# A change to a kernel

A Trainium2 kernel in raw Bass. Each change is traced through the code before it is run; then its result is given, and at the end why.

## The inputs

From the reference program:

~~~python
D_MODEL = 1024
BATCH = 1
SEQ = 512
DEPTH = 1
HEAD_DIM = 128
HEADS_PER_GROUP = 4
DILATION_GROUPS = ((128, 1), (512, 4), (2048, 16))
N_GROUPS = 3
ATT_WIDTH = HEADS_PER_GROUP * HEAD_DIM
QKV_WIDTH = N_GROUPS * ATT_WIDTH
BAND_BLOCK = 128
LRU_WIDTH = D_MODEL
LRU_BLOCKS = 16
LRU_BLOCK_DIM = LRU_WIDTH // LRU_BLOCKS
CONV_WIDTH = 4
LRU_C = 8.0
N_BRANCHES = 2
NORM_EPS = 1e-6
NEG_INF = -1e30
SPLIT_SIZES = (QKV_WIDTH, QKV_WIDTH, QKV_WIDTH, ATT_WIDTH, LRU_WIDTH, LRU_WIDTH, N_BRANCHES * D_MODEL)
IN_WIDTH = 3 * QKV_WIDTH + ATT_WIDTH + 2 * LRU_WIDTH + N_BRANCHES * D_MODEL
DEPTH_2 = 2
GRID_W = 64
CTX_LEN = 256
D_MIX = D_MODEL
N_MIXERS = 4
GROUP_W = D_MIX // N_MIXERS
N_PARTS = 10
D_IN = N_PARTS * GROUP_W
CONV_A_K = 31
DIFF_HEADS = 4
DIFF_DQK = GROUP_W // (2 * DIFF_HEADS)
DIFF_DV = 2 * DIFF_DQK
ROPE_HALF = DIFF_DQK // 2
ROPE_BASE = 10000.0
Q_BLOCK = 128
CHUNK = 128
SG_GROUPS = 4
SG_DIM = GROUP_W // SG_GROUPS
CONV_D_K = 3
D_FF = 4 * D_MODEL
def setup_inputs(seed=0):
    out = dict(first_inputs(seed))
    for name, value in second_inputs(seed + 1).items():
        if name != "x":
            out[name + "_2"] = value
    return out
def setup_inputs(seed=0):
    import zlib
    import numpy as np
    out = dict(_drawn_inputs(seed))
    spreads = {}
    factors = {'b_mod': 3.873,
     'g_pre': 3.011,
     'conv_b': 6.335,
     'b_rg': 60.387,
     'b_ig': 48.782,
     'g_post': 3.747,
     'conv_a_b_2': 8.0,
     'ln_a_g_2': 7.551,
     'ln_a_b_2': 64.0,
     'lam_q1_2': 4.619,
     'lam_k1_2': 6.512,
     'lam_q2_2': 8.0,
     'lam_k2_2': 8.0,
     'subln_g_2': 7.421,
     'sg_ln_g_2': 8.0,
     'sg_ln_b_2': 64.0,
     'sg_b_2': 7.877,
     'norm2_g_2': 4.059}
    for name, (base, spread) in spreads.items():
        noise = np.random.default_rng([zlib.crc32(name.encode()), seed]).standard_normal(out[name].shape)
        drawn = base * np.exp(spread * noise) if base else spread * noise
        out[name] = __import__('jax').numpy.asarray(drawn.astype(out[name].dtype))
    for name, factor in factors.items():
        out[name] = (out[name] * factor).astype(out[name].dtype)
    return out
~~~

## The kernel

This version passes the check below. Parts that the changes do not touch are left out, as marked.

~~~python
import math
from contextlib import ExitStack
import numpy as np
import concourse.bass as bass
from concourse import mybir
F32 = mybir.dt.float32
F32R = mybir.dt.float32r
ACT = mybir.ActivationFunctionType
ALU = mybir.AluOpType
AX_X = mybir.AxisListType.X
P = 128
D = 1024
KT = D // P
T = 512
TC = 256
DH = 128
EPS = 1e-6
TX = T + TC
NEG = -1e30
CW = 256
WF = KT * CW
L2 = 2
GW = 256
TAPS_A = 31
FF = 4096
NFB = FF // D
XPA = TX + 60
XPD = TX + 4
# ... lines 29 to 35 stand in the diff
C_GL = C_U + N_U
C_MRG = C_GL + N_GL
C_PA = C_MRG + N_MRG
C_PB = C_PA + N_PA
C_WO = C_PB + N_PB
QK_AT, V_AT, G_AT = (0, 7, 14, 17), (3, 10), (6, 13)
C_L = C_WO + N_WO
N_WIN, N_WOUT, N_FF = 10, 4, 8 * NFB
N_L = N_WIN + N_WOUT + N_FF
N_CHUNKS = C_L + L2 * N_L
M1, M2 = 3 * KT, 6 * KT
N_MV = M1 + L2 * M2
MV_RING = 3
W_RING = 3
N_FIRST = 3
def w_place(n):
    return n if n < 5 else n % W_RING
def mv_tile(t):
    return t // 2 + (0 if t % 2 else KT) if t < 2 * KT else t
def mv_slots():
    slots, t = {}, 2 * KT
    def take(n, count):
        nonlocal t
        slots[n] = range(t, t + count)
        t += count
    for n in range(N_FIRST, C_U):
        take(n, 3 if n in (14, 15) else 2)
# ... lines 63 to 69 left out
    for b in range(NFB):
        for m_ in range(8):
            take(C_L + N_WIN + N_WOUT + 8 * b + m_, 2 if m_ < 4 else 1)
# ... lines 73 to 120 left out
        self.nc, self.base = nc, ceil32(base)
    def at(self, name, shape, kb, dt=F32):
# ... lines 123 to 129 left out
        self.eng, self.sem, self.n = eng, sem, 0
# ... lines 131 to 139 left out
class Side:
    def __init__(self, sem, name, w, st, bc, sd, rs, nt):
# ... lines 142 to 146 left out
        self.scaled, self.high, self.shifted, self.low = (
            sem(f"{name}_{x}") for x in ("scaled", "high", "shifted", "low"))
def tile(ap, i):
    return ap[:, bass.ds(i, 1), :].rearrange("p o t -> p (o t)")
def build(nc, wst, mst, cbt, vec, xrs, xin, cin, gst, cst, msk, rop, row, sgw, sgb, out):
    with ExitStack() as ctx:
        m = Map(nc, nc.sbuf_base)
        def sem(name):
            return ctx.enter_context(nc.semaphore(name))
# ... lines 156 to 165 left out
        cT = m.at("cT", [P, KT, TC], 76)
# ... lines 167 to 199 left out
        banks = ctx.enter_context(nc.psum_tensor("banks", [P, 8, 512], F32))
        acc = banks[:, 0:4, :].rearrange("p (c b) t -> p c (b t)", c=2)
        aux = banks[:, 4:8, :]
        flat = banks[:].rearrange("p a b -> p (a b)")
        ctx_acc = banks[:, 1, :].rearrange("p (c t) -> p c t", c=2)
# ... lines 205 to 212 left out
        def own_bank(n, c):
            if n in (2, 3):
                return aux[:, 2 * c + n - 2, :]
            return acc[:, c, T * (n % 2):T * (n % 2) + T]
# ... lines 217 to 228 left out
        vb = [m.at(f"vb{b}", [P, 3, 4, 2 * P], kb) for b, kb in enumerate((152, 188))]
# ... lines 230 to 239 left out
        ntc = m.at("ntc", [P, 3, TC], 204.84375)
        nsq1 = m.at("nsq1", [P, KT, TC], 152)
        hch = m.at("hch", [P, KT, TC], 128, F32R)
        hcl = m.at("hcl", [P, KT, TC], 136, F32R)
# ... lines 244 to 246 left out
        nsqc = m.at("nsqc", [P, KT, TC], 160)
        nsqm = m.at("nsqm", [P, KT, TC], 136)
# ... lines 249 to 261 left out
        dconv = m.at("dconv", [P, 2, XPD - 2], 174.8125)
# ... lines 263 to 276 left out
        fch = m.at("fch", [P, KT, TC], 176, F32R)
        fcl = m.at("fcl", [P, KT, TC], 184, F32R)
# ... lines 279 to 291 left out
        acc_ready = [sem(f"acc_ready{c}") for c in range(2)]
        acc_free = [sem(f"acc_free{c}") for c in range(2)]
# ... lines 294 to 299 left out
        x_kept, x_again = sem("x_kept"), sem("x_again")
        stacked = [sem(f"stacked{b}") for b in range(2)]
        x_back = [sem(f"x_back{b}") for b in range(2)]
        SX = Side(sem, "x_norm", T, aux[:, 3, 0:4], aux[:, 1, 0:T], sdx, rsx, ntx)
        SC = Side(sem, "c_norm", TC, aux[:, 0, 0:2], aux[:, 2, 0:TC], sdq, rsq, ntc)
        eps_set, coefs = sem("eps_set"), sem("coefs")
        ctx_part, x_part, ctx_free, x_free = (sem(x) for x in ("ctx_part", "x_part", "ctx_free", "x_free"))
        u_tap0, u_done = sem("u_tap0"), sem("u_done")
        g_loaded = [sem(f"g_loaded{s}") for s in range(2)]
        lru_ps, lru_ri, lru_ta, lru_z, lru_sq, lru_out, lru_hi, lru_lo = (
            sem(f"lru_{x}") for x in ("ps", "ri", "ta", "z", "sq", "out", "hi", "lo"))
        lru_e, lru_sp = sem("lru_e"), sem("lru_sp")
        at_s, at_m, at_nm, at_e, at_p, at_t, at_pt, at_o, at_out = (
            sem(f"at_{x}") for x in ("s", "m", "nm", "e", "p", "t", "pt", "o", "out"))
        ath_done, atl_done = sem("ath_done"), sem("atl_done")
        pa_ready, pa_free = sem("pa_ready"), sem("pa_free")
        mix_done, mxh_done, mxl_done = sem("mix_done"), sem("mxh_done"), sem("mxl_done")
        x_done, post_scaled = sem("x_done"), sem("post_scaled")
        ld_ctx, ld_vec = sem("ld_ctx"), sem("ld_vec")
        ld_sg = sem("ld_sg")
        ld_rope, ld_rows = ([sem(f"ld_{x}{l}") for l in range(L2)] for x in ("rope", "rows"))
        lam_s, lam_e = sem("lam_s"), sem("lam_e")
        glu, cx_zero, conv_step = sem("glu"), sem("cx_zero"), sem("conv_step")
        rot, roped = sem("rot"), sem("roped")
        m_mean, m_cen, m_sq, m_st, m_sd, m_rs, m_bc, m_t, m_fin, gelus = (
            sem(f"ln_{x}") for x in ("mean", "cen", "sq", "st", "sd", "rs", "bc", "t", "fin", "gelu"))
        sv_cen, sv_squared, sv_root = (sem(f"sv_{x}") for x in ("cen", "squared", "root"))
# ... lines 327 to 333 stand in the diff
        sg_added = sem("sg_added")
        f_hi, f_sq, f_lo = (sem(f"ff_{x}") for x in ("hi", "sq", "lo"))
        qk_hi, qk_lo = sem("qk_hi"), sem("qk_lo")
        stored = sem("stored")
        n_pre, n_post = Norm(SX, True), Norm(SX, False)
        n_mix, n_ff, c_mix, c_ff = [], [], [], []
        for l in range(L2):
            n_mix.append(Norm(SX, True))
            n_ff.append(Norm(SX, True))
            c_mix.append(Norm(SC, True))
            if l == 0:
                c_ff.append(Norm(SC, True))
        n_fin = Norm(SX, False)
        block = ctx.enter_context(nc.Block())
        def attend(pe, g):
            def scores(u):
                h, r = u // 4, u % 4
                rows_ = slice(r * P, (r + 1) * P)
                qk = qkb[h % 2]
                if r == 0:
                    for c in range(2):
                        pe.wait_ge(acc_free[c], QK_AT[h] + 3)
                pe.wait_ge(at_m, u)
                pe.matmul(at_sc[:, 0:T], qk[:, 0, rows_], qk[:, 3, :], start=True, stop=True)
                for i in (1, 2):
                    o = T + (i - 1) * P
                    last = pe.matmul(at_sc[:, o:o + P], qk[:, i, rows_], qk[:, 3 + i, rows_], start=True, stop=True)
# ... lines 361 to 417 left out
        def layer(pe, l, gemm, norm_sums, norm_spread, wait_low, weights, step):
            X, XC = [(hxh, hxl, 0, T)], [(hxh, hxl, 0, T), (hch, hcl, T, TC)]
            base = C_L + l * N_L
            own = XC if l == 0 else X
# ... lines 422 to 430 left out
            def by_token(n, s, blocks, place, at):
                wh, wl = (w.rearrange("p (k f) -> p k f", k=KT) for w in (whi[s][:], wlo[n % W_RING][:]))
                for i, b in enumerate(blocks):
# ... lines 434 to 440 left out
            def scores(v):
# ... lines 442 to 457 left out
                else:
                    for e in range(2):
                        for i in range(2):
                            o = TC * (2 * e + i)
                            last = pe.matmul(score[:, o:o + TC], st[:, i, (4 + e) * P:(5 + e) * P], st[:, 2 + i, T:TX],
# ... lines 463 to 526 left out
            def fill(g):
                for v in range(p.units):
                    if g == p.scores(v):
                        scores(v)
                    if g == p.values(v):
                        values(v)
                    if g == p.turned(v):
                        turn(v)
                if g == p.mean:
                    means()
                if g == p.sums:
                    variances()
                if g == p.spread:
                    spread()
                if g == p.mix:
                    s_mixed()
            for j in range(5):
                rhs = XC if j in (3, 4) or l == 0 and j > 1 else X
                if j == 0:
                    gemm(base, 0, rhs, first=(l == 0), ready=lambda k: wait_low(SX, n_mix[l], k),
                         between={(0, 5): lambda: norm_sums(SC, c_mix[1], nsqm)} if l else {})
                elif j == 1 and l:
                    gemm(base + 1, 1, rhs, between={(0, 1): lambda: norm_spread(SC, c_mix[1])})
                elif j == 3:
                    wait_low(SC, c_mix[l], KT - 1)
                    gemm(base + 3, 1, rhs, between={(0, 3): lambda: rotated(0, base + 2)})
                elif j == 4:
                    weights(base + 4)
                    for c in range(2):
                        pe.wait_ge(acc_free[c], base + 4)
                        by_token(base + 4, 0, (3 * c, 3 * c + 1, 3 * c + 2),
                                 lambda b: acc[:, c, CW * (b - 3 * c):CW * (b - 3 * c) + CW],
                                 lambda i: rotated(1, base + 3) if (c, i) == (0, 3) else None).then_inc(acc_ready[c], 1)
                else:
                    gemm(base + j, j % 2, rhs)
            for j in range(5, N_WIN):
                n = base + j
                weights(n)
                if j == 5:
                    per = 3 if l == 0 else 2
                    def at(i):
                        if (c, i) == (0, 2 * per):
                            pe.wait_ge(acc_free[1], n)
                        if i % per == 0:
                            fill(8 * c + i // per)
                    for c in range(2):
                        pe.wait_ge(acc_free[c], n)
                        by_token(n, 1, (2 * c, 2 * c + 1, 4 + c)[:per],
                                 lambda b: acc[:, c, CW * (b % 2):CW * (b % 2) + CW] if b < 4 else ctx_acc[:, b - 4, :],
# ... lines 576 to 588 stand in the diff
            def o_turned(c):
                pe.wait_ge(o_n, 2 * l + c + 1)
                pe.wait_ge(q_on, u0 + p.units)
                for j in range(nj):
# ... lines 593 to 600 stand in the diff
            C = XC[1:]
            if l == 0:
                weights(n)
                for c in range(2):
                    pe.wait_ge(acc_free[c], n)
                    for k in range(KT):
                        last = step(n, 1, k, c, C)
                    last.then_inc(ctx_part, 1)
                for c in range(2):
                    for k in range(KT):
                        if (c, k) == (0, 4):
                            norm_sums(SC, c_ff[0], nsqc)
                        if (c, k) == (1, 0):
                            norm_spread(SC, c_ff[0])
                        last = step(n, 1, k, c, X)
                    last.then_inc(acc_ready[c], 1)
                n += 1
                weights(n)
                for k in range(KT):
                    if k == 4:
                        norm_sums(SX, n_ff[0], nsq2)
                    wait_low(SC, c_ff[0], k)
                    for c in range(2):
                        if k == 0:
                            pe.wait_ge(ctx_free, c + 1)
                        step(n, 0, k, c, C)
                norm_spread(SX, n_ff[0])
                for k in range(KT):
                    wait_low(SX, n_ff[0], k)
                    for c in range(2):
                        if k == 0:
                            pe.wait_ge(acc_free[c], n)
                        last = step(n, 0, k, c, X)
                        if k == KT - 1:
                            last.then_inc(acc_ready[c], 1)
            else:
                gemm(n, 1, own)
                norm_sums(SX, n_ff[l], nsq2)
                norm_spread(SX, n_ff[l])
                gemm(n + 1, 0, own, ready=lambda k: wait_low(SX, n_ff[l], k))
            base += N_WOUT
            hid = [(fxh, fxl, 0, T), (fch, fcl, T, TC)] if l == 0 else [(fxh, fxl, 0, T)]
            for b in range(0, NFB):
                for kind in range(2):
                    for i in range(4):
# ... lines 646 to 648 left out
                        if l == 0 and n == base + N_FF - 1:
                            weights(n)
                            for c in range(2):
                                pe.wait_ge(acc_free[c], n)
                                for k in range(KT):
                                    last = step(n, 1, k, c, hid[:1])
                                last.then_inc(x_part, 1)
                            for c in range(2):
                                for k in range(KT):
                                    if (c, k) == (1, 0):
                                        norm_sums(SX, n_mix[1], nsq3, 1)
                                    last = step(n, 1, k, c, hid[1:])
                                last.then_inc(acc_ready[c], 1)
# ... lines 662 to 666 left out
                        gemm(n, i % 2, hid if kind else own, ready=ready)
        def layer_act(act, l, split, norm_square, norm_root, norm_high, mod_shift):
            base = C_L + l * N_L
            two = l == 0
            wx = TX if two else T
# ... lines 672 to 676 left out
            def high(b):
                w = TX if two or b else T
                act.wait_ge(roped, 4 * l + 2 * b + 2)
                act.activation(qk_h[b][:, :, 0:w], qk[b][:, :, 0:w], ACT.Copy).then_inc(qk_hi, 1)
            for j, (dst, func) in enumerate(((av, ACT.Copy), (sigt, ACT.Sigmoid), (qk[0], ACT.Copy),
# ... lines 682 to 684 left out
                wj = TX if two or j in (3, 4) else T
                if j > 2:
                    high(j - 3)
                for c in range(2):
                    act.wait_ge(acc_ready[c], n + 1)
                    if j == 2 and two:
                        act.activation(dst[:, c, 0:T], acc[:, c, 0:T], func)
                        ins = act.activation(dst[:, c, T:TX], acc[:, c, T:TX], func, scale=QSCALE)
                    elif j == 1 and two:
                        act.activation(dst[:, c, 0:T], acc[:, c, 0:T], func)
                        ins = act.activation(dst[:, c, T:TX], acc[:, c, TX:TX + TC], func)
                    else:
                        ins = act.activation(dst[:, c, 0:wj], acc[:, c, 0:wj], func)
# ... lines 698 to 705 left out
            def evict(j, c):
                n = base + j
                if j == 5:
                    act.wait_ge(qk_kept[0], 32 * (l + 1))
                    act.wait_ge(stacked[0], 16 * stacks_in(l, 0))
                    act.wait_ge(acc_ready[c], n + 1)
                    if two and c:
                        act.activation(svn[:, 4:6, :], ctx_acc, ACT.Copy).then_inc(ctx_out, 1)
                    act.activation(svn[:, 2 * c:2 * c + 2, :].rearrange("p b f -> p (b f)"), acc[:, c, 0:T], ACT.Copy
                                   ).then_inc(acc_free[c], 1)
                elif j < 8:
# ... lines 717 to 722 left out
                    act.wait_ge(acc_ready[c], n + 1)
                    if two and c:
                        oc = T + (3 if j == 7 else 0)
                        act.activation(dst[:, :, oc:oc + TC], ctx_acc, ACT.Copy).then_inc(ctx_out, 1)
                    act.activation(dst[:, c, o:o + T], acc[:, c, 0:T], ACT.Copy).then_inc(acc_free[c], 1)
# ... lines 728 to 730 left out
            def upto(g):
                while done[0] + 8 < g and done[0] < 80:
                    done[0] += 8
                    evict(5 + (done[0] - 8) // 16, (done[0] - 8) // 8 % 2)
            def exp(v, part):
                upto(p.scores(v))
# ... lines 737 to 741 left out
                pv, w = prob[:, v % 2, :, :], (TX if v % p.per < 4 else TC)
# ... lines 743 to 745 left out
                else:
                    for e in range(2):
                        o = 2 * e + part
                        ins = act.activation(pv[:, part, TC * e:TC * e + TC], score[:, o * TC:o * TC + TC], ACT.Exp,
# ... lines 750 to 752 left out
            def scaled(v):
                upto(p.values(v))
                h, j, z = v // p.per, v % p.per, 4 * (v % 2)
                act.wait_ge(q_o, u0 + v + 1)
                for e in range(1 if j < 4 else 2):
                    ins = act.activation(onat[:, j + e, 64 * h:64 * h + 64], vals[:, 64 * e:64 * e + 64], ACT.Identity,
                                         scale=drs[:, z + 2 * e:z + 2 * e + 1])
                ins.then_inc(q_on, 1)
            def out(v):
                upto(p.turned(v))
                w = TX if v % p.per < 4 else 2 * TC
# ... lines 764 to 767 left out
            def square_o(c):
                act.wait_ge(q_on, u0 + p.units * (c + 1) // 2)
                act.activation(osq[:, 0:nj, :], onat[:, 0:nj, c * P:(c + 1) * P], ACT.Square).then_inc(o_sq, 1)
# ... lines 771 to 775 left out
            def run(v0, v1):
                for part in range(2):
                    exp(v0, part)
                for v in range(v0, v1):
                    if v + 1 < v1:
                        exp(v + 1, 0)
                    if v > v0:
                        scaled(v - 1)
# ... lines 784 to 788 left out
            scaled(p.cut - 1)
            act.wait_ge(acc_free[1], base + 7)
            for j in range(nj):
                ins = act.activation(svn[:, j, :], svn[:, j, :], ACT.Gelu_apprx_tanh, accum_out=sv_sum[:, j:j + 1])
            ins.then_inc(gelus, 1)
            act.activation(ug[:, :, 0:wx], ug[:, :, 0:wx], ACT.Gelu_apprx_tanh).then_inc(gelus, 1)
            upto(p.mean)
            act.wait_ge(m_cen, l + 1)
            act.activation(sqm[:, :, 0:wx], yca[:, :, 0:wx], ACT.Square).then_inc(m_sq, 1)
            act.wait_ge(sv_cen, l + 1)
            for j in range(nj):
                ins = act.activation(svq[:, j, :], svn[:, j, :], ACT.Square, accum_out=sv_sq[:, j:j + 1])
            ins.then_inc(sv_squared, 1)
            square_o(0)
            act.wait_ge(sv_squared, l + 1)
            act.activation(sv_sd[:, 0:nj], sv_sq[:, 0:nj], ACT.Sqrt, bias=epsc, scale=1.0 / GW).then_inc(sv_root, 1)
            upto(p.sums)
            act.wait_ge(m_st, l + 1)
            act.activation(lnd[:, 0:nj], ps_st[:, 0:nj], ACT.Sqrt, bias=epsc, scale=1.0 / GW).then_inc(m_sd, 1)
            root_o(0)
            upto(p.spread)
            def affine(c, src, func, g, b):
                act.activation(src[:, c, 0:wx], src[:, c, 0:wx], func, bias=vcol(b, c, 1), scale=vcol(g, c, 1)
                               ).then_inc(m_fin, 1)
            for c in range(2):
                act.wait_ge(m_t, 2 * l + c + 1)
                affine(c, yca, ACT.Silu, f"lag{l}", f"lab{l}")
            upto(p.mix)
            run(p.cut, p.units)
            upto(89)
# ... lines 819 to 824 stand in the diff
                elif k in (6, 7):
                    act.wait_ge(acc_free[1], base + N_WIN)
                    x, xc = dconv[:, c, 0:T], dconv[:, c, T + 2:T + 2 + TC]
                elif k in (0, 1):
                    act.wait_ge(m_fin, 2 * l + 2)
                    x, xc = yca[:, c, 0:T], yca[:, c, T:TX]
                else:
                    act.wait_ge(o_t, 2 * l + c + 1)
                    x, xc = y_att[c][:, 0:T], y_att[c][:, T:TX]
                ins = act.activation(hxh[:, k, :], x, ACT.Copy)
# ... lines 835 to 849 stand in the diff
                scaled(last)
# ... lines 851 to 859 stand in the diff
                for c in range(2):
                    act.wait_ge(acc_free[c], n + 1)
                    norm_square(SX, xT, nsq2, 2 * j + c)
                    if two:
                        norm_square(SC, cT, nsqc, 2 * j + c)
                split(n + 2)
            n = base + N_WOUT - 1
            act.wait_ge(coefs, 2 * l + 2)
            if two:
                for c in range(2):
                    act.wait_ge(ctx_free, c + 1)
                    norm_square(SC, cT, nsqc, KT - 2 + c)
                norm_root(SC, c_ff[0])
                act.wait_ge(acc_free[0], n + 1)
                norm_square(SX, xT, nsq2, KT - 2)
                for k in range(KT):
                    if k == 5:
                        act.wait_ge(acc_free[1], n + 1)
                        norm_square(SX, xT, nsq2, KT - 1)
                    norm_high(SC, c_ff[0], hch, k, mod_shift(1, k, 1))
            else:
                for c in range(2):
                    act.wait_ge(acc_free[c], n + 1)
                    norm_square(SX, xT, nsq2, KT - 2 + c)
            norm_root(SX, n_ff[l])
            for k in range(KT):
                norm_high(SX, n_ff[l], hxh, k, mod_shift(1, k, 0))
            split(n + 2)
            base += N_WOUT
            def ff(b, end=False):
                for i in range(2):
                    for s in range(2):
                        n = 8 * b + (base + 2 * i + s)
                        for c in range(2):
                            t = 4 * i + 2 * s + c
                            f0 = KT * b + (KT * NFB * l + t)
                            act.wait_ge(acc_ready[c], n + 1)
                            act.wait_ge(f_sq, f0 + 1)
                            act.activation(relu[:, c, 0:wx], acc[:, c, 0:wx], ACT.Relu).then_inc(acc_free[c], 1)
                            act.wait_ge(acc_free[c], n + 1)
                            ins = act.activation(fxh[:, t, :], relu[:, c, 0:T], ACT.Square)
                            if two:
# ... lines 902 to 904 left out
                for i in range(4):
                    if end and i < 3:
                        for c in range(2):
                            act.wait_ge(acc_free[c], 8 * b + base + 4 + i + 1)
                            norm_square(SX, xT, (nsq3, nsqf)[l], 2 * i + c)
                            if two:
# ... lines 911 to 936 left out
        def layer_dve(dve, link, l, split, norm_inverse, norm_scale, modulate, modulation, coefficients):
            base = C_L + l * N_L
            two = l == 0
            wx = TX if two else T
# ... lines 941 to 949 left out
            wc = XPA - 30 if two else T
            p = PLAN[l]
            u0 = p.u0
            for o, w in ((0, 15), (T + 15, 30), (TX + 45, 15))[:3 if two else 2]:
# ... lines 954 to 966 left out
            def low(b):
                w = TX if two or b else T
# ... lines 969 to 985 left out
            for j in range(5):
                n = base + j
                if j == 1:
# ... lines 989 to 992 left out
                    for c in range(2):
                        dve.wait_ge(acc_free[c], n + 1)
                        for o, d, w in ((0, 15, T), (T, T + 45, TC))[:2 if two else 1]:
# ... lines 996 to 1001 left out
                if j == 2:
                    conv(13 if two else 11)
                if j > 2:
                    rotate(j - 3)
                    if j == 4:
                        split(n + 1)
                    low(j - 3)
                    conv((7, 9)[j - 3] if two else 11)
                if j != 3:
                    split(n + 2)
            def cx_pads():
                dve.wait_ge(stacked[0], 16 * stacks_in(l, 0))
                for b in range(2):
                    dve.wait_ge(qk_kept[b], 32 * (l + 1))
                for o, w in ((0, 1), (T + 1, 2), (TX + 3, 1))[:3 if two else 2]:
                    ins = dve.memset(cx[:, :, o:o + w], 0.0)
                ins.then_inc(cx_zero, 1)
            def evict(j, c):
                n = base + j
                if j == 5 and c:
                    cx_pads()
                if j == 8:
                    dve.wait_ge(acc_free[1], n)
                    dve.wait_ge(acc_ready[c], n + 1)
                    if two and c:
                        dve.tensor_tensor(cx[:, :, T + 3:T + 3 + TC], ctx_acc, cx[:, :, T + 3:T + 3 + TC], ALU.mult
                                          ).then_inc(ctx_out, 1)
                    dve.tensor_tensor(cx[:, c, 1:1 + T], acc[:, c, 0:T], cx[:, c, 1:1 + T], ALU.mult
                                      ).then_inc(acc_free[c], 1)
                if j == 9:
                    dve.wait_ge(d_taps, 2 * l + 2)
                    dve.wait_ge(acc_ready[c], n + 1)
                    ins = dve.tensor_tensor(dconv[:, c, 0:T], acc[:, c, 0:T], dconv[:, c, 0:T], ALU.mult)
                    if two and c:
                        ins = dve.tensor_tensor(dconv[:, :, T + 2:T + 2 + TC], ctx_acc, dconv[:, :, T + 2:T + 2 + TC],
                                                ALU.mult)
                    ins.then_inc(acc_free[c], 1)
                if c and j < 8:
                    due[0] = n + 2
            due = [None]
            def weights_due():
                if due[0] is not None:
                    split(due[0])
                due[0] = None
            def short_conv():
                wd = XPD - 2 if two else T
                dve.wait_ge(acc_free[1], base + 9)
                for tap in range(3):
                    for c in range(2):
                        w = vcol(f"cdw{l}", 3 * c + tap, 1)
                        if tap == 0:
                            ins = dve.tensor_scalar(dconv[:, c, 0:wd], cx[:, c, 0:wd], w, None, ALU.mult)
                        else:
                            dve.wait_ge(d_step, 4 * l + 2 * (tap - 1) + c + 1)
                            ins = dve.scalar_tensor_tensor(dconv[:, c, 0:wd], cx[:, c, tap:tap + wd], w,
                                                           dconv[:, c, 0:wd], ALU.mult, ALU.add)
                        ins.then_inc(d_step if tap < 2 else d_taps, 1)
            done = [0]
            def upto(g):
                while done[0] + 8 < g and done[0] < 80:
                    done[0] += 8
                    evict(5 + (done[0] - 8) // 16, (done[0] - 8) // 8 % 2)
            def maxima(v):
                upto(p.scores(v))
                z = 4 * (v % 2)
                dve.wait_ge(q_s, u0 + v + 1)
                if v % p.per < 4:
                    dve.tensor_reduce(dnm[:, z:z + 2], score.rearrange("p (i k) -> p i k", i=2), AX_X, ALU.max,
                                      negate=True).then_inc(q_m, 1)
                else:
                    dve.tensor_reduce(dnm[:, z:z + 4], score[:, 0:4 * TC].rearrange("p (i k) -> p i k", i=4), AX_X,
                                      ALU.max, negate=True).then_inc(q_m, 1)
            def combine(v):
# ... lines 1075 to 1082 left out
                for e in range(2 if ctx_ else 1):
                    o, w = (TC * e, TC) if ctx_ else (0, TX)
# ... lines 1085 to 1105 left out
            def run(v0, v1, more=0, late=()):
                maxima(v0)
                for v in range(v0, v1):
                    if v + 1 < v1:
                        maxima(v + 1)
                    weights_due()
# ... lines 1112 to 1120 left out
            upto(p.mean)
            dve.wait_ge(m_mean, l + 1)
            for c in range(2):
                for o, so, w in ((0, 0, T), (T, T + 30, TC))[:2 if two else 1]:
# ... lines 1125 to 1131 left out
            dve.tensor_tensor(svn[:, 0:nj, :], svn[:, 0:nj, :], by_row(sv_mean), ALU.subtract).then_inc(sv_cen, 1)
            weights_due()
            sub_sums(0)
            dve.wait_ge(sv_root, l + 1)
            link(dve.reciprocal(sv_rs[:, 0:nj], sv_sd[:, 0:nj]))
            dve.tensor_tensor(snat[:, 0:nj, :], svn[:, 0:nj, :], by_row(sv_rs), ALU.mult).then_inc(s_nat, 1)
            upto(p.sums)
            weights_due()
            dve.wait_ge(m_sd, l + 1)
            dve.reciprocal(lnr[:, 0:nj], lnd[:, 0:nj]).then_inc(m_rs, 1)
            upto(p.spread)
            dve.wait_ge(m_bc, l + 1)
            for c in range(2):
                dve.tensor_tensor(yca[:, c, 0:wx], yca[:, c, 0:wx], score[:, 0:wx], ALU.mult).then_inc(m_t, 1)
            upto(p.mix)
            weights_due()
            dve.wait_ge(gelus, 2 * l + 2)
            for i, (c, ps) in enumerate(((1, score), (0, turned))):
                dve.wait_ge(s_mix, 2 * l + i + 1)
                if i:
                    dve.wait_ge(s_out, 2 * l + 1)
                dve.wait_ge(sg_bias, 2 * l + 2)
                dve.scalar_tensor_tensor(tmp[:, 0:wx].rearrange("p (j q) -> p j q", q=P),
                                         ps[:, 0:wx].rearrange("p (j q) -> p j q", q=P), vcol(f"sgg{l}", c, 1),
                                         bsg[:, c:c + 1, :].to_broadcast([P, nj, P]), ALU.mult, ALU.add
                                         ).then_inc(sg_added, 1)
                dve.wait_ge(sg_added, 2 * l + i + 1)
# ... lines 1159 to 1166 stand in the diff
                src = {4: ug, 6: dconv, 0: yca}.get(k - c)
                x = src[:, c, 0:T] if src is not None else y_att[c][:, 0:T]
                o = T + 2 if src is dconv else T
                xc = src[:, c, o:o + TC] if src is not None else y_att[c][:, T:TX]
                dve.wait_ge(y_hi, KT * l + i + 1)
                ins = dve.tensor_tensor(hxl[:, k, :], x, hxh[:, k, :].bitcast(F32), ALU.subtract)
# ... lines 1173 to 1186 stand in the diff
                    g0 = mod2_0 + 2 * (3 * KT * part + 2 * KT) + z
                    x_ = tile(dst, t)
                    ins = dve.scalar_tensor_tensor(x_, acc[:, c, o:o + w], small[:, bass.ds(2 * t + g0, 1)], x_,
                                                   ALU.mult, ALU.add)
                ins.then_inc(done, 1)
            both = (0, 1) if two else (0,)
            base += N_WIN
            dve.wait_ge(x_back[0], 16 * (l + 1))
            dve.wait_ge(x_back[1], 32 + 16 * l)
            for j in range(N_WOUT - 1):
                n = base + j
                for c in range(2):
                    dve.wait_ge(acc_ready[c], n + 1)
                    residual(2 * j + c, c, 0, both, acc_free[c])
                split(n + 2)
            n = base + N_WOUT - 1
            def last_x(c):
                dve.wait_ge(acc_ready[c], n + 1)
                residual(KT - 2 + c, c, 0, (0,), acc_free[c])
            if two:
                for c in range(2):
                    dve.wait_ge(ctx_part, c + 1)
                    residual(KT - 2 + c, c, 0, (1,), ctx_free)
                norm_inverse(SC, c_ff[0])
                last_x(0)
                modulate(SC, c_ff[0], cT, hch, hcl, 1, 1, late={5: lambda: last_x(1)})
            else:
# ... lines 1214 to 1222 left out
            def ff(b, end=False):
                for i in range(2):
                    for s in range(2):
                        n = 8 * b + (base + 2 * i + s)
                        for c in range(2):
# ... lines 1228 to 1235 left out
                            if two:
# ... lines 1237 to 1241 left out
                for i in range(4):
                    n = 8 * b + (base + 4 + i)
                    if end and two and i == 3:
# ... lines 1245 to 1248 left out
                        for c in range(2):
                            dve.wait_ge(acc_ready[c], n + 1)
# ... lines 1251 to 1258 left out
                    for c in range(2):
                        dve.wait_ge(acc_ready[c], n + 1)
                        residual(2 * i + c, c, 1, both, acc_free[c])
                    if not (end and (not two and i > 1)):
                        split(n + 2)
                    ff_modulation(b, 4 + i)
                    if end and two and i == 2:
# ... lines 1266 to 1270 left out
        def _(sync):
# ... lines 1272 to 1275 left out
            def load_w(n):
                sync.wait_ge(acc_ready[1], n - W_RING + 1)
# ... lines 1278 to 1294 left out
            sync.wait_ge(acc_ready[1], N_FIRST)
# ... lines 1296 to 1307 left out
            def keep_qk(l, b):
                w = TX if l == 0 or b else T
                if b == 0:
                    sync.wait_ge(x_kept, 16 * (l + 1))
                    sync.wait_ge(SX.low, KT * (n_mix[l].m + 1))
                    sync.wait_ge(SC.scaled, KT * (c_mix[l].m + 1))
                for part, src in enumerate((qk_h[b], qk_l[b])):
# ... lines 1315 to 1322 left out
            def load_stack(l, h):
# ... lines 1324 to 1330 left out
                for b, parts in enumerate(STACKED):
                    w = TX if l == 0 or b else T
                    for i, part in enumerate(parts):
# ... lines 1334 to 1343 left out
            for n in range(N_CHUNKS):
                if n == C_L + N_WIN + N_WOUT:
# ... lines 1346 to 1348 left out
                if n == C_PB:
                    sync.wait_ge(acc_ready[1], C_PB)
# ... lines 1351 to 1371 left out
        def _(pool):
# ... lines 1373 to 1388 left out
            pool.wait_ge(acc_ready[1], C_PB)
# ... lines 1390 to 1416 left out
        def _(pe):
            def gemm(n, s, rhs, first=False, ready=None, between={}, order=tuple(range(KT)), at=None, fill=None):
                weights(n)
                steps = [(k, c) for k in order for c in range(2)] if ready else \
                    [(k, c) for c in range(2) for k in order]
                for k, c in steps:
                    if (c, k) in between:
                        between[c, k]()
                    if fill:
                        fill(n, KT * c + k)
                    if k == order[0] and not first:
# ... lines 1428 to 1430 left out
                    last = step(n, s, k, c, rhs, order, at and (lambda r: at(n, c)))
                    if k == order[-1]:
                        last.then_inc(acc_ready[c], 1)
# ... lines 1434 to 1454 left out
            def step(n, s, k, c, rhs, order=(0, KT - 1), at=None):
                wh = whi[s][:].rearrange("p (k c f) -> p k c f", k=KT, f=P)
                wl = wlo[w_place(n)][:].rearrange("p (k c f) -> p k c f", k=KT, f=P)
                for w, part in ((wh, 0), (wh, 1), (wl, 0)):
                    for r in rhs:
                        o = at(r) if at else acc[:, c, r[2]:r[2] + r[3]]
                        last = pe.matmul(o, w[:, k, c, :], r[part][:, k, :],
                                         start=(k == order[0] and w is wh and part == 0),
                                         stop=(k == order[-1] and w is wl))
                return last
            HX = [(hxh, hxl, 0, T)]
            def fill(n, i):
                attend(pe, 16 * (n - FILLED) + i)
            def gemm_by_token(n, s):
                weights(n)
                wh, wl = (w.rearrange("p (k f) -> p k f", k=KT) for w in (whi[s], wlo[w_place(n)]))
                for c in range(2):
                    if n > N_FIRST:
                        pe.wait_ge(acc_free[c], n - 3 if n < 6 else n - 1)
                    for i in range(2):
                        o = own_bank(n, c)[:, CW * i:CW * i + CW]
                        b = slice(P * (2 * c + i), P * (2 * c + i) + P)
                        for k in range(KT):
                            if k % 2 == 0:
                                fill(n, KT * c + 4 * i + k // 2)
# ... lines 1480 to 1482 left out
                    last.then_inc(acc_ready[c], 1)
# ... lines 1484 to 1486 left out
            for k in range(KT):
                pe.wait_ge(first_lo, k + 1)
                wait_low(SX, n_pre, k)
                for n in range(N_FIRST):
                    for c in range(2):
                        last = step(n, n, k, c, HX, at=lambda r: own_bank(n, c))
                        if k == KT - 1:
                            last.then_inc(acc_ready[c], 1)
            for n in range(N_FIRST, C_MRG):
# ... lines 1496 to 1498 left out
                else:
                    gemm(n, s, HX, at=own_bank, fill=fill)
# ... lines 1501 to 1510 left out
            for j in range(N_PA):
# ... lines 1512 to 1515 left out
                for c in range(4):
# ... lines 1517 to 1527 left out
                    last.then_inc(pa_ready if c < 2 else acc_ready[c % 2], 1)
# ... lines 1529 to 1534 left out
            gemm(C_WO + 2, 0, HX, between={(0, 4): lambda: norm_sums(SC, c_mix[0], nsq1),
# ... lines 1536 to 1540 left out
            for c in range(2):
                pe.wait_ge(acc_free[c], C_L)
                for k in range(KT):
                    wait_low(SC, c_mix[0], k)
                    step(C_L, 0, k, c, [(*hc, T, TC)])
# ... lines 1546 to 1548 left out
            for c in range(2):
                for k in range(KT):
                    step(C_L + 1, 1, k, c, [(*hc, T + TC, TC)])
            norm_sums(SX, n_mix[0], nsq2)
            norm_spread(SX, n_mix[0])
            for l in range(L2):
                layer(pe, l, gemm, norm_sums, norm_spread, wait_low, weights, step)
# ... lines 1556 to 1558 left out
        def _(act):
# ... lines 1560 to 1562 left out
            def split(n):
# ... lines 1564 to 1567 left out
                if n > N_FIRST:
                    act.wait_ge(acc_ready[1], n - 1 if n > 5 else n - 3)
# ... lines 1570 to 1575 left out
            def norm_high(d, q, hi, k, shift):
                act.wait_ge(d.scaled, KT * q.m + k + 1)
# ... lines 1578 to 1614 left out
            def evict(n, c):
                act.wait_ge(acc_ready[c], n + 1)
# ... lines 1617 to 1625 left out
            def u_out(n, c):
                t = 2 * (n - C_U) + c
                act.wait_ge(acc_ready[c], n + 1)
# ... lines 1629 to 1654 left out
            for n in range(C_GL, C_MRG):
                for c in range(2):
                    act.wait_ge(acc_ready[c], n + 1)
# ... lines 1658 to 1661 left out
            def merged(j):
                for c in range(2):
                    act.wait_ge(acc_ready[c], C_MRG + j + 1)
                    act.activation(tile(gates, 2 * j + c), own_bank(C_MRG + j, c), ACT.Sigmoid).then_inc(acc_free[c], 1)
                split(C_MRG + j + 2)
            for j in range(N_MRG):
# ... lines 1668 to 1670 left out
                for g, (dst, b) in enumerate(((r_, "b_rg"), (i_, "b_ig"))):
# ... lines 1672 to 1689 left out
            for j in range(N_WO):
                n = C_WO + j
                for c in range(2):
                    act.wait_ge(acc_ready[c], n + 1)
                    act.activation(in_order(nsq[:, 2 * j + c, :]), by_residue(acc[:, c, 0:T]), ACT.Square
# ... lines 1695 to 1719 left out
        def _(dve):
# ... lines 1721 to 1747 left out
            def norm_scale(d, q, src, k, scale):
# ... lines 1749 to 1752 left out
                dve.scalar_tensor_tensor(d.nt[:, k % 3, :], src[:, k, :], scale, d.bc, ALU.mult, ALU.mult
                                         ).then_inc(d.scaled, 1)
# ... lines 1755 to 1769 left out
            def coefficients(l):
                link(dve.tensor_tensor(mod2, mvc[:], vcol(f"ada_b{l}"), ALU.add))
                for i, g in enumerate(("n1g", "n2g")):
# ... lines 1773 to 1833 left out
            for n in range(N_FIRST, C_GL):
# ... lines 1835 to 1841 left out
                for i in range(16):
                    attend_dve(dve, link, 16 * (n - FILLED) + i)
                    for k, t in enumerate(MV_SLOTS.get(n, ())):
# ... lines 1845 to 1876 left out
            for j in range(N_PA):
                for c in range(4):
                    t = 4 * j + c
                    dve.wait_ge(pa_ready if c < 2 else acc_ready[c % 2], 2 * j + c + 1 if c < 2 else C_PA + j + 1)
# ... lines 1881 to 1887 left out
            for j in range(N_PB):
                n = C_PB + j
                for c in range(2):
                    t = 2 * j + c
                    dve.wait_ge(acc_ready[c], n + 1)
# ... lines 1893 to 1902 left out
            for j in range(N_WO):
                n = C_WO + j
                for c in range(2):
                    dve.wait_ge(SX.squared, KT * n_post.i + 2 * j + c + 1)
                    dve.tensor_copy(in_order(o32[:, 2 * j + c, :]), by_residue(acc[:, c, 0:T])).then_inc(acc_free[c], 1)
# ... lines 1908 to 1944 left out
def layout(inp):
# ... lines 1946 to 1997 left out
    c = np.reshape(inp["ctx_2"][0].T, (KT, P, TC)).transpose(1, 0, 2)
# ... lines 1999 to 2045 left out
~~~

## The check

Each version is built for the chip and then run in the instruction-level simulator with its race detector on. The run must end, and the outputs must be finite and agree with the reference within bounds. A version can fail by a data race, a semaphore race, a deadlock, NaN or inf, wrong values, a read of memory that it has not written, or a refusal by the build. The simulator fills memory that was never written with NaN and refuses most reads of bytes that still belong to an earlier tile.

## Change 1, to the kernel above

~~~diff
--- before.py
+++ after.py
@@ -29,7 +29,7 @@
 CONV_STEPS = 2 * TAPS_A
 QSCALE = 32 ** -0.5
 W_IN_ORDER = (0, 1, 2, 3, 4, 6, 5, 8, 9, 7)
-Y_ORDER = (4, 5, 6, 7, 0, 1, 2, 3)
+Y_ORDER = (4, 5, 0, 1, 6, 7, 2, 3)
 N_ATT, N_U, N_GL, N_MRG, N_PA, N_PB, N_WO = 20, 4, 4, 8, 2, 4, 4
 C_ATT = 0
 C_U = C_ATT + N_ATT
@@ -327,7 +327,7 @@
         s_nat, s_mix, s_out, sg_bias = (sem(x) for x in ("sg_nat", "sg_mix", "sg_out", "sg_bias"))
         pads, d_step, d_taps = sem("pads"), sem("d_step"), sem("d_taps")
         y_hi, y_lo = sem("y_hi"), sem("y_lo")
-        ctx_out = sem("ctx_out")
+        ctx_out, hx_free = sem("ctx_out"), sem("hx_free")
         q_s, q_m, q_e, q_w, q_t, q_pt, q_o, q_on = (
             sem(f"diff_{x}") for x in ("s", "m", "e", "w", "t", "pt", "o", "on"))
         o_sq, o_var, o_sd, o_n, o_t = (sem(f"sub_{x}") for x in ("sq", "var", "sd", "n", "t"))
@@ -576,13 +576,17 @@
                                  at).then_inc(acc_ready[c], 1)
                     continue
                 for c in range(2):
-                    for k in range(KT):
-                        fill(16 * (j - 5) + 8 * c + k)
-                        if k == 0:
+                    tail = j == N_WIN - 1 and c == 1
+                    order = Y_ORDER if tail else tuple(range(KT))
+                    for i, k in enumerate(order):
+                        fill(16 * (j - 5) + 8 * c + i)
+                        if i == 0:
                             pe.wait_ge(acc_free[c], n)
-                        if k == 0 and c == 0 and l == 0:
+                        if i == 0 and c == 0 and l == 0:
                             pe.wait_ge(ctx_out, j - 5)
-                        last = step(n, j % 2, k, c, own, at=lambda r: ctx_acc[:, c, :] if r[2] else acc[:, c, 0:T])
+                        last = step(n, j % 2, k, c, own, order, lambda r: ctx_acc[:, c, :] if r[2] else acc[:, c, 0:T])
+                        if tail and i < 4:
+                            last.then_inc(hx_free, 1)
                     last.then_inc(acc_ready[c], 1)
             for g in range(80, 90):
                 fill(g)
@@ -593,8 +597,10 @@
                     last = pe.transpose(y_att[c][:, j * P:(j + 1) * P], onat[:, j, c * P:(c + 1) * P], ident)
                 last.then_inc(o_t, 1)
             base += N_WIN
+            if l == 0:
+                pe.wait_ge(ctx_out, 5)
             gemm(base, 0, own, ready=lambda k: pe.wait_ge(y_lo, KT * l + Y_ORDER.index(k) + 1),
-                 between={(0, 0): lambda: o_turned(0), (0, 2): lambda: o_turned(1)}, order=Y_ORDER)
+                 between={(0, 7): lambda: o_turned(0), (0, 2): lambda: o_turned(1)}, order=Y_ORDER)
             for j in range(1, N_WOUT - 1):
                 gemm(base + j, j % 2, own)
             n = base + N_WOUT - 1
@@ -819,6 +825,10 @@
             def y_high(i):
                 k = Y_ORDER[i]
                 c = k % 2
+                if i < 4:
+                    act.wait_ge(hx_free, 4 * l + i + 1)
+                else:
+                    act.wait_ge(acc_ready[1], base + N_WIN)
                 if k in (4, 5):
                     act.wait_ge(s_out, 2 * l + 2)
                     x, xc = ug[:, c, 0:T], ug[:, c, T:TX]
@@ -835,15 +845,14 @@
                 if two:
                     ins = act.activation(hch[:, k, :], xc, ACT.Copy)
                 ins.then_inc(y_hi, 1)
-            act.wait_ge(acc_ready[1], base + N_WIN)
             last = p.units - 1
-            if not two:
-                scaled(last)
-                square_o(1)
             y_high(0)
             y_high(1)
             if two:
                 out(last)
+            else:
+                scaled(last)
+                square_o(1)
             y_high(2)
             y_high(3)
             if two:
@@ -851,9 +860,10 @@
                 square_o(1)
             y_high(4)
             root_o(1)
-            for i in range(5, KT):
-                y_high(i)
+            y_high(5)
             split(base + N_WIN + 1)
+            y_high(6)
+            y_high(7)
             base += N_WIN
             for j in range(N_WOUT - 1):
                 n = base + j
@@ -1159,8 +1169,7 @@
                 dve.tensor_tensor(ug[:, c, 0:wx], tmp[:, 0:wx], ug[:, c, 0:wx], ALU.mult).then_inc(s_out, 1)
             run(p.cut, p.units, late={p.cut: short_conv, p.cut + 1: lambda: split(base + N_WIN),
                                          p.cut + 2: lambda: sub_norm(0)})
-            upto(89)
-            weights_due()
+            upto(80)
             def y_low(i):
                 k = Y_ORDER[i]
                 c = k % 2
@@ -1173,14 +1182,18 @@
                 if two:
                     ins = dve.tensor_tensor(hcl[:, k, :], xc, hch[:, k, :].bitcast(F32), ALU.subtract)
                 ins.then_inc(y_lo, 1)
-            for i in range(4):
-                y_low(i)
+            y_low(0)
+            y_low(1)
+            upto(89)
+            y_low(2)
+            y_low(3)
             sub_sums(1)
             y_low(4)
             sub_norm(1)
-            for i in range(5, KT):
-                y_low(i)
+            y_low(5)
             split(base + N_WIN + 1)
+            y_low(6)
+            y_low(7)
             def residual(t, c, part, segs, done):
                 for z in segs:
                     dst, o, w = ((xT, 0, T), (cT, T, TC))[z]
~~~

### Trace

**Step 1. The hunks in order.**
- `Y_ORDER` becomes (4, 5, 0, 1, 6, 7, 2, 3). It indexes tiles of hxh, hxl, hch and hcl.
- A new semaphore `hx_free` is created beside `ctx_out`.
- The last in-projection chunk (j = 9, c = 1) runs its k steps in `Y_ORDER`. It increments `hx_free` after each of its first four steps.
- Before the first out-projection `gemm(base, 0, own, ...)`, layer 0 gains `pe.wait_ge(ctx_out, 5)`. `o_turned(0)` moves from key (0, 0) to key (0, 7).
- `y_high` gains a wait on `hx_free` (i < 4) or on `acc_ready[1]` (i ≥ 4). The single earlier `acc_ready[1]` wait goes, and `scaled(last)` and `square_o(1)` for layer 1 move after `y_high(1)`.
- The ScalarE `split(base + N_WIN + 1)` moves between `y_high(5)` and `y_high(6)`.
- VectorE: `upto(89)` and `weights_due()` become `upto(80)`. `upto(89)` now follows `y_low(1)`, and `split` moves before `y_low(6)`.

**Step 2. Does the reordered tail accumulate correctly?** The call passes `order` and the lambda as the last two positionals of `step(n, s, k, c, rhs, order, at)`. For c = 1, start is set at k = order[0] = 4 (w is wh, part 0) and stop at k = order[-1] = 3. `fill` receives 16·4 + 8 + i = 72 to 79, the same numbers as before. `acc_free[c]` is waited on at i = 0. For c = 0 the order is range(KT), so start falls at k = 0. All eight tiles are summed once, so only the rounding order changes.

**Step 3. Can `y_high(0)` overwrite a tile that PE still reads?** `y_high(0)` writes hxh[:, 4] and, in layer 0, hch[:, 4]. It waits for `hx_free` ≥ 4l + 1. The increment sits on the last matmul of step i = 0 of c = 1, which comes after all the hxh, hxl, hch and hcl reads of k = 4. The c = 0 pass read k = 4 earlier on the same queue, and the Trainium skill's TensorE page states that matmuls start and complete in program order. Trip i = 3 (k = 1) waits for 4l + 4. Trips i = 4 to 7 wait for `acc_ready[1]` ≥ base + 10, set by the final matmul of n = base + 9. `y_low` writes hxl only after `y_hi`, which follows these waits. Only PE increments `hx_free`, four per layer, so layer 1 starts at 4 and waits for 5 to 8. The overwrite is ordered.

**Step 4. Does removing `weights_due()` lose a split?** `evict` sets `due[0] = n + 2` only for `c and j < 8`, so the last setting is at evict(7, 1), with done = 48. `short_conv` runs late at p.cut and waits for `acc_free[1]` ≥ base + 9. VectorE itself provides that in evict(8, 1), after evict(7, 1). `run` calls `weights_due()` on each trip, and there are late entries at p.cut + 1 and p.cut + 2, so a further call follows. Nothing is pending at the removed call.

**Step 5. `upto` by hand.** `upto(80)` advances while done + 8 < 80. It reaches done = 72, whose evict is (5 + 64//16, 64//8 % 2) = (9, 0). `upto(89)` takes done to 80 and runs evict(9, 1). So evict(9, 1) now follows `y_low(0)` and `y_low(1)`, unless an earlier `upto` already ran it. `y_high(4)` (k = 6) waits for `acc_free[1]` ≥ base + 10, and evict(9, 1) supplies it without needing anything from `y_high(4)`. No cycle here.

**Step 6. Why must the new PE wait exist?** In layer 0 the out-projection writes `acc[:, 0, T:TX]`. acc for c = 0 is banks 0 and 1, so those columns are the first half of bank 1. `ctx_acc` is `banks[:, 1, :]`, the same bytes, and evict(9, 1) reads it. The `acc_free[0]` wait of step (4, 0) does not cover that read, and `y_lo` for k = 4 may now come before evict(9, 1). The wait on `ctx_out` is meant to stand for that eviction.

**Step 7. Can `ctx_out` reach 5?** The increments are:
- j = 5, ScalarE: `act.activation(svn[:, 4:6, :], ctx_acc, ACT.Copy).then_inc(ctx_out, 1)`, under `if two and c`. Count 1.
- j = 6 and j = 7, ScalarE: `act.activation(dst[:, :, oc:oc + TC], ctx_acc, ACT.Copy).then_inc(ctx_out, 1)`, under `if two and c`. Counts 2 and 3.
- j = 8, VectorE: `dve.tensor_tensor(cx[...], ctx_acc, ..., ALU.mult).then_inc(ctx_out, 1)`. Count 4.
- j = 9, VectorE: the `ctx_acc` product is assigned to `ins`, and the only increment is `ins.then_inc(acc_free[c], 1)`. No `ctx_out`.

The total is 4. The waits `pe.wait_ge(ctx_out, j - 5)` confirm it: j = 6 needs 1, j = 7 needs 2, j = 8 needs 3 and j = 9 needs 4, each being the eviction of the previous chunk. No diff line adds a fifth increment.

**Step 8. Could an unprinted line supply the fifth?** An extra increment before j = 9 would let the j − 5 waits pass one eviction early, against how that count is used. One after it would have had no purpose in the passing code, whose highest wait was 4. The one printed reader of `ctx_acc` without a `ctx_out` increment is evict(9, 1), and it is printed whole. Lines 698 to 705 and 717 to 722 are left out, and nothing printed points to an increment there. In layer 1, `two` is false, so nothing is added there, and layer 1 comes after this wait anyway.

**Step 9. What follows on the machine?** PE finishes `fill(80)` to `fill(89)` of layer 0 and reaches `pe.wait_ge(ctx_out, 5)` with the value at 4. ScalarE goes on to `y_high(6)`, k = 2, which waits for `o_t` ≥ 1 from `o_turned(0)`, and that lies inside the blocked gemm. VectorE `y_low(6)` waits for `y_hi` ≥ 7. All three stop for good.

**Step 10. The other moves, briefly.** Had the gemm run, key (0, 7) places `o_turned(0)` before k = 7 and key (0, 2) places `o_turned(1)` before k = 2. Both precede the waits for `y_lo` at index 6 and 7, which need `o_t` 1 and 2. That order is consistent. Nothing earlier shows a race: layer 0's early overwrites are held by `hx_free` (step 3). One more semaphore is created, and the total cannot be formed from the printed lines.

**Step 11. Weighing.** The unmet wait of step 7 holds on every schedule. It is met in layer 0, before the first out-projection matmul. The remaining doubt is an unprinted `ctx_out` increment. The forecast is a hang of PE at `ctx_out` 5, with ScalarE and VectorE behind it.

Verdict before the run: it deadlocks (chance of passing: 5 in 100).

### Result

The version deadlocked.

~~~text
DeadlockException: Deadlock detected!
simulate(): machine quiescent with 13 timeline(s) still parked — deadlock:
  Core 0: PE is stuck at I-5752 (EventSemaphore, just before kernel.py:1474): ctx_out (Sem233) is 4 and must be >= 5. Everything found on this core that adds to it has run; DVE I-15961 (TensorTensor, kernel.py:1037) is the last in program order.
  Core 0: PL is stuck at I-886 (TensorTensor, kernel.py:1390): c_norm_squared (Sem149) is 8 and must be >= 10. ACT I-13574 (Activation, kernel.py:1585) would add 1, but comes 6 instructions after I-13566, where ACT is stuck; 15 more instructions would add to it.
  Core 0: DVE is stuck at I-16070 (TensorTensor, kernel.py:1181): y_hi (Sem231) is 6 and must be >
~~~

## Trying a fix

Step 7 found this fault. PE is the engine stuck at `ctx_out` 4, needing 5, and the named DVE TensorTensor made the last increment. DVE's own line, `y_hi` at 6, is cut; it follows from step 9. The repair waits for evict(9, 1) through `acc_free[1]`.

~~~diff
--- before.py
+++ after.py
@@ -599,5 +599,5 @@
             base += N_WIN
             if l == 0:
-                pe.wait_ge(ctx_out, 5)
+                pe.wait_ge(acc_free[1], base)
             gemm(base, 0, own, ready=lambda k: pe.wait_ge(y_lo, KT * l + Y_ORDER.index(k) + 1),
                  between={(0, 7): lambda: o_turned(0), (0, 2): lambda: o_turned(1)}, order=Y_ORDER)
~~~

At that line `base` already includes `N_WIN`, so the wait asks for the count that `y_high(4)` also awaits. evict(9, 1) supplies it on the instruction that reads `ctx_acc`, and needs nothing from the blocked gemm. The matmuls into bank 1 are thus ordered after that read. No semaphore or increment is added. The remaining risk is a race from the new y order or the moved splits, in left-out code that the deadlock hid. Chance of passing: 84 in 100.

The patched version passed the check.

The run confirms that the new wait is met and that the check finds no race behind it; the patched version was not run on a chip. The patch cures the fault: `acc_free[1]` at `base` marks the `ctx_acc` read of evict(9, 1). It gives up only the overlap of the first `acc[:, 0, 0:T]` matmul with that eviction; `step` issues the first matmul into bank 1 directly after it. The moved splits and the new y order were not tested alone.

## Why change 1 failed

The deciding rule is the code's arithmetic: on a semaphore that each increment raises by 1, as with `ctx_out`, a `wait_ge` needs as many increments as it names, and evict(9, 1) signals only `acc_free[c]`.

The earlier kernel had no such wait. Its `upto(89)` stood before every `y_low` on VectorE, so the last eviction preceded each `y_lo` that the gemm awaits.

A chip would hang too (not run); the Trainium skill's page on debugging hangs lists unsatisfiable semaphore waits as a cause.

The trace in hindsight. The forecast was right, and by the true cause: step 7 decided it, and step 9's chain agrees with the message. Step 8 inferred that left-out lines held no fifth increment; the message settles that with "Everything found on this core that adds to it has run". Step 4's claim that a further `weights_due()` follows leans on left-out lines of `run`; the patched version passed with the call removed, which agrees with it. The ordering in steps 3 and 10 could be shown only in part by the failing run, which stopped with `y_hi` at 6, and the pass of the patched version bears it out under the check.

To carry over. When a change adds a wait for one more count of an existing semaphore, list every increment that can run before it and check that the event meant to be awaited carries one; here the last eviction signalled only `acc_free`.
